# A change to a kernel

A Trainium2 kernel in Tile. Each change is traced through the code before it is run; then its result is given, and at the end why.

## The inputs

From the reference program:

~~~python
D_MODEL = 2048
BATCH = 1
SEQ = 256
DEPTH = 1
D_MIX = D_MODEL
GM_GROUPS = 8
GM_DIM = 128
GM_WIDTH = GM_GROUPS * GM_DIM
CHUNK = 128
NA_HEADS = 16
HEAD_DIM = 64
NA_WIDTH = NA_HEADS * HEAD_DIM
IN_WIDTH = 2 * GM_WIDTH + 3 * NA_WIDTH
GRID_W = 64
NA_ROWS = 8
NA_COLS = 16
N_KEYS = 128
N_EXPERTS = N_KEYS * N_KEYS
PEER_HEADS = 8
PEER_QDIM = 256
PEER_QHALF = PEER_QDIM // 2
PEER_TOPK = 16
PEER_CHUNK = 128
ALPHA = (2.0 * DEPTH) ** 0.25
BETA = (8.0 * DEPTH) ** -0.25
LN_EPS = 1e-5
kernel_name = "hymba_gmlp_natten_peer_deepnorm"
_first_inputs = setup_inputs
_narrow_inputs = setup_inputs
~~~

The reference program's inputs, by name, type and shape:

~~~text
x: float32 [1, 256, 2048]
w_in: float32 [1, 2048, 5120]
b_in: float32 [1, 5120]
v_norm_g: float32 [1, 1024]
v_norm_b: float32 [1, 1024]
w_spatial: float32 [1, 8, 128, 128]
b_spatial: float32 [1, 8, 128]
rpb: float32 [1, 16, 15, 31]
w_out: float32 [1, 2048, 2048]
b_out: float32 [1, 2048]
ln1_g: float32 [1, 2048]
ln1_b: float32 [1, 2048]
peer_wq: float32 [1, 2048, 2048]
peer_subkeys: float32 [1, 8, 2, 128, 128]
peer_u: float32 [1, 16384, 2048]
peer_v: float32 [1, 16384, 2048]
ln2_g: float32 [1, 2048]
ln2_b: float32 [1, 2048]
~~~

## The kernel

This version passes the check below.

~~~python
from contextlib import ExitStack
import numpy as np
import concourse.bass as bass
import concourse.tile as tile
from concourse import mybir
from concourse._compat import with_exitstack
F32 = mybir.dt.float32
F32R = mybir.dt.float32r
I32 = mybir.dt.int32
BF16 = mybir.dt.bfloat16
U32 = mybir.dt.uint32
AF = mybir.ActivationFunctionType
OP = mybir.AluOpType
AX = mybir.AxisListType
P = 128
T = 256
D = 2048
KD = D // P
GRP = 8
NH = 16
HD = 64
PH = 8
TK = 16
NKEY = 128
ALPHA = 2.0 ** 0.25
EPS = 1e-5
LOW = -3.0e38
RAW_BUFS = 5
LOOK = 3
MORE = 4
DENSE = 3
CAP = (49, 28, 28)
FIRST = (0, CAP[0], CAP[0] + CAP[1])
NB = sum(CAP)
VBUFS = 5
NONE = 128.0 * 200
LAST = 3
HEAD = 3
KEPT1 = 2
EARLY = 0
VEC_PER_UNIT = 0.64
class Unit:
    __slots__ = ("mm", "pre", "post", "early", "dest", "src")
    def __init__(self, mm, pre=None, post=None, early=None, dest=None):
        self.mm, self.pre, self.post, self.early, self.dest = mm, pre, post, early, dest
@with_exitstack
def tile_encoder_block(ctx: ExitStack, tc: tile.TileContext, a, out):
    nc = tc.nc
    vec, act, pool, pe = nc.vector, nc.scalar, nc.gpsimd, nc.tensor
    const = ctx.enter_context(tc.tile_pool(name="const", bufs=1))
    xsp = ctx.enter_context(tc.tile_pool(name="xsp", bufs=1))
    rawp = ctx.enter_context(tc.tile_pool(name="rawp", bufs=RAW_BUFS))
    hlp = ctx.enter_context(tc.tile_pool(name="hlp", bufs=LOOK + 1))
    dram = ctx.enter_context(tc.tile_pool(name="dram", bufs=1, space=bass.MemoryType.DRAM))
    psp = ctx.enter_context(tc.tile_pool(name="psp", bufs=1, space=bass.MemoryType.PSUM))
    ctx.enter_context(tc.manual_schedule())
    def bank(i):
        return psp.tile([P, 512], F32, name=f"bank{i}", tag=f"bank{i}")
    def const_tile(shape, name, dt=F32):
        return const.tile(shape, dt, name=name, tag=name)
    def load_const(name, shape, src):
        t = const_tile(shape, name)
        pool.dma_start(t, src)
        return t
    def row_bcast(ap1d, n):
        return bass.AP(tensor=ap1d.tensor, offset=ap1d.offset, ap=[[0, P], [1, n]])
    loads, units = [], []
    fin = {"rest": [], "rest1": []}
    def add_stream(src, us):
        assert len(us) == 2 * src.shape[0]
        for i, u in enumerate(us):
            u.src = (0, len(loads) + i // 2, i % 2)
        for r in range(src.shape[0]):
            loads.append(src[r])
        units.extend(us)
    state = dict(split=0, mm=0, load=0, out=0)
    raws, HL = {}, {}
    vraws = {}
    lanes = {}
    posts = []
    def emit_load():
        r = state["load"]
        if r >= len(loads):
            return
        raws[r] = [rawp.tile([P, 1024], F32, name="raw", tag="raw"), 2]
        if r >= 2:
            nc.sync.dma_start(raws[r][0], loads[r])
        elif r == 1:
            for q, h in ((0, 0), (1, 0), (1, 1), (0, 1)):
                nc.sync.dma_start(raws[q][0][:, h * 512:(h + 1) * 512], loads[q][:, h * 512:(h + 1) * 512])
        state["load"] += 1
    def emit_split():
        n = state["split"]
        if n >= len(units):
            return
        if units[n].early:
            units[n].early()
        kind, r, h = units[n].src
        src = vraws if kind else raws
        raw = src[r][0][:, h * 512:(h + 1) * 512]
        if units[n].dest:
            H, L = units[n].dest()
        else:
            p = hlp
            if more:
                p = more["p"] if more["n"] > LOOK else hlp
                more["n"] = (more["n"] + 1) % (LOOK + 1 + MORE)
            H = p.tile([P, 512], F32R, name="H", tag="H")
            L = p.tile([P, 512], F32R, name="L", tag="L")
        if len(H.shape) == 3:
            raw = raw.rearrange("p (k t) -> p k t", t=T)
        act.activation(H, raw, AF.Copy)
        vec.tensor_tensor(L, raw, H.bitcast(F32), op=OP.subtract)
        HL[n] = (H, L)
        state["split"] += 1
        src[r][1] -= 1
        if src[r][1] == 0:
            del src[r]
            if kind:
                emit_values()
            else:
                emit_load()
    more = {}
    credit = {"v": 0.0}
    def step_lanes():
        credit["v"] = min(credit["v"] + VEC_PER_UNIT, VEC_PER_UNIT)
        for key in list(lanes):
            if key[:2] == "to" and credit["v"] <= -0.6:
                continue
            q = lanes[key]
            while q:
                try:
                    credit["v"] -= next(q[0]) or 0.0
                    break
                except StopIteration:
                    q.pop(0)
            if not q:
                del lanes[key]
    def add_bg(key, gen):
        lanes.setdefault(key, []).append(gen)
    def drain_lanes():
        while lanes:
            step_lanes()
    def flush_posts():
        now = posts[:]
        del posts[:]
        for f in now:
            f()
    def run_units(upto):
        while state["mm"] < upto:
            n = state["mm"]
            ahead = 0
            while state["split"] < len(units):
                u = units[state["split"]]
                if state["split"] > n and ahead == 2 or not u.dest and state["out"] > LOOK + (MORE if more else 0):
                    break
                state["out"] += not u.dest
                ahead += 1
                emit_split()
            u = units[n]
            if u.pre:
                u.pre()
            H, L = HL.pop(n)
            state["out"] -= not u.dest
            if u.mm:
                u.mm(H, L)
            flush_posts()
            if u.post:
                posts.append(u.post)
            state["mm"] += 1
            step_lanes()
    xs = {}
    def new_x():
        xs["X"] = xsp.tile([P, KD, 2, T], F32R, name="xHL", tag="xHL")
        xs["H"], xs["L"] = xs["X"][:, :, 0, :], xs["X"][:, :, 1, :]
    new_x()
    def stationary_units(bank_of, finish):
        st = {}
        us = []
        for j in range(4):
            def pre(j=j):
                if j == 0:
                    st["ps"] = bank_of()
            def mm(H, L, j=j):
                ps = st["ps"]
                for i in range(4):
                    k = 4 * j + i
                    h, l = H[:, i * P:(i + 1) * P], L[:, i * P:(i + 1) * P]
                    pe.matmul(ps, lhsT=h, rhs=xs["X"][:, k].rearrange("p j t -> p (j t)"),
                              start=k == 0, stop=False)
                    pe.matmul(ps[:, T:], lhsT=l, rhs=xs["H"][:, k, :], start=False, stop=k == KD - 1)
            us.append(Unit(mm, pre=pre, post=(lambda: finish(st.pop("ps"))) if j == 3 else None))
        return us
    def moving_unit(sH, sL, dst, first, last, tbs=(0, 1)):
        def mm(H, L):
            for tb in tbs:
                h, l, ps = sH(tb), sL(tb), dst(tb)
                pe.matmul(ps, lhsT=h, rhs=H, start=first, stop=False)
                pe.matmul(ps, lhsT=l, rhs=H, start=False, stop=False)
                pe.matmul(ps, lhsT=h, rhs=L, start=False, stop=last)
        return mm
    pre_stack = ExitStack()
    prem = pre_stack.enter_context(tc.tile_pool(name="prem", bufs=1))
    mixH = prem.tile([P, KD, T], F32R, name="mixH")
    mixL = prem.tile([P, KD, T], F32R, name="mixL")
    res = prem.tile([P, 2, D], F32, name="res")
    q_stack = ExitStack()
    preq = q_stack.enter_context(tc.tile_pool(name="preq", bufs=1))
    qT = preq.tile([P, GRP, T], F32, name="qT")
    kT = preq.tile([P, GRP, T], F32, name="kT")
    val = preq.tile([P, 2, 1024], F32, name="val")
    vg = preq.tile([P, 2, 1024], F32, name="vg")
    uT = preq.tile([P, GRP, T], F32, name="uT")
    wsT = preq.tile([P, GRP, P], F32, name="wsT")
    bsb = preq.tile([P, GRP, P], F32, name="bsb")
    vng = preq.tile([P, 1024], F32, name="vng")
    vnb = preq.tile([P, 1024], F32, name="vnb")
    rr = {"n": 0}
    free_banks = [0, 1, 2, 7]
    def next_bank():
        i = free_banks[rr["n"] % 4]
        rr["n"] += 1
        return bank(i)
    def halves(ps, then):
        t = const.tile([P, T], F32, name="half", tag="w", bufs=3)
        act.activation(t, ps[:, T:], AF.Copy)
        then(ps[:, :T], t)
    def q_finish(b):
        def f(ps):
            def add(p, t):
                vec.scalar_tensor_tensor(t, p, binT[:, b:b + 1], t, op0=OP.add, op1=OP.add)
                vec.tensor_scalar(qT[:, b, :], t, HD ** -0.5, None, op0=OP.mult)
            halves(ps, add)
        return f
    def k_finish(b):
        def f(ps):
            halves(ps, lambda p, t: vec.scalar_tensor_tensor(kT[:, b, :], p, binT[:, 8 + b:9 + b], t,
                                                             op0=OP.add, op1=OP.add))
            if b == 0:
                add_bg("att1", pause(4))
            for h in range(2):
                add_bg("att%d" % h, attention(h, 2 * b + h))
        return f
    def u_finish(b):
        def f(ps):
            halves(ps, lambda p, t: vec.tensor_tensor(uT[:, b, :], p, t, op=OP.add))
            posts.append(lambda: act.activation(uT[:, b, :], uT[:, b, :], AF.Gelu, bias=binT[:, 16 + b:17 + b],
                                                scale=1.0))
        return f
    def moving_units(cg, dest, after):
        st = {}
        us = []
        def fin():
            for tb in range(2):
                vec.tensor_tensor(dest(tb), st[tb], st["b"], op=OP.add)
            if after:
                after()
        for k in range(KD):
            def pre(k=k):
                if k == 0:
                    st[0], st[1] = next_bank(), next_bank()
                    st["b"] = preq.tile([P, 512], F32, name="brow", tag="brow", bufs=1)
                    nc.sync.dma_start(st["b"], row_bcast(a["b_row"][cg], 512))
            us.append(Unit(
                moving_unit(lambda tb, k=k: xs["H"][:, k, tb * P:(tb + 1) * P],
                            lambda tb, k=k: xs["L"][:, k, tb * P:(tb + 1) * P],
                            lambda tb: st[tb], k == 0, k == KD - 1),
                pre=pre, post=fin if k == KD - 1 else None))
        return us
    def ln_scale(st, n):
        mv = const.tile([P, 2], F32, name="mv", tag="mv", bufs=2)
        vec.bn_aggr(mv, st[:, :n, :])
        sd = const.tile([P, 1], F32, name="sd", tag="sd", bufs=2)
        act.activation(sd, mv[:, 1:2], AF.Sqrt, bias=epst, scale=1.0)
        rs = const.tile([P, 1], F32, name="rs", tag="rs", bufs=2)
        vec.reciprocal(rs, sd)
        return mv, rs
    att_stack = ExitStack()
    attp = att_stack.enter_context(tc.tile_pool(name="attp", bufs=2))
    biases = {}
    def load_bias(h):
        if h < NH and h not in biases:
            t = attp.tile([P, 2, T], F32, name="abias", tag="abias", bufs=3)
            nc.sync.dma_start(t, a["bias"][h])
            biases[h] = t
    def attention(lane, h):
        j, o = h // 2, HD * (h % 2)
        sb, tb_ = (3, 4) if lane == 0 else (5, 6)
        load_bias(h)
        bt = biases[h]
        sc = bank(sb)
        for qb in range(2):
            pe.matmul(sc[:, qb * T:(qb + 1) * T], lhsT=qT[o:o + HD, j, qb * P:(qb + 1) * P],
                      rhs=kT[o:o + HD, j, :], start=True, stop=True)
        yield
        s2 = attp.tile([P, 2, T], F32, name="s2", tag="s2")
        mx = attp.tile([P, 2], F32, name="mx", tag="mx")
        sm = attp.tile([P, 2], F32, name="sm", tag="sm")
        for qb in range(2):
            vec.tensor_tensor_reduce(out=s2[:, qb, :], in0=sc[:, qb * T:(qb + 1) * T], in1=bt[:, qb, :],
                                     scale=1.0, scalar=LOW, op0=OP.add, op1=OP.max, accum_out=mx[:, qb:qb + 1])
        nm = attp.tile([P, 2], F32, name="nm", tag="nm")
        vec.tensor_scalar(nm, mx, -1.0, None, op0=OP.mult)
        load_bias(h + 2)
        yield
        for qb in range(2):
            act.activation(s2[:, qb, :], s2[:, qb, :], AF.Exp, bias=nm[:, qb:qb + 1], scale=1.0,
                           accum_out=sm[:, qb:qb + 1])
        yield
        rc = attp.tile([P, 2], F32, name="rc", tag="rc")
        vec.reciprocal(rc, sm)
        for qb in range(2):
            vec.tensor_scalar(s2[:, qb, :], s2[:, qb, :], rc[:, qb:qb + 1], None, op0=OP.mult)
        yield
        tp = bank(tb_)
        for qb in range(2):
            for kb in range(2):
                pe.transpose(tp[:, kb * T + qb * P:kb * T + (qb + 1) * P], s2[:, qb, kb * P:(kb + 1) * P], ident)
        yield
        pT = attp.tile([P, 2, T], F32, name="pT", tag="pT")
        act.activation(pT.rearrange("p k q -> p (k q)"), tp, AF.Copy)
        yield
        pv = bank(tb_)
        for kb in range(2):
            pe.matmul(pv[o:o + HD, :T], lhsT=val[:, kb, h * HD:(h + 1) * HD], rhs=pT[:, kb, :],
                      start=kb == 0, stop=kb == 1)
        yield
        act.activation(mixH[o:o + HD, GRP + j, :], pv[o:o + HD, :T], AF.Copy)
        yield
        vec.tensor_tensor(mixL[o:o + HD, GRP + j, :], pv[o:o + HD, :T],
                          mixH[o:o + HD, GRP + j, :].bitcast(F32), op=OP.subtract)
    def pause(n):
        for _ in range(n):
            yield
    def v_norm():
        for tb in range(2):
            act.activation(vg[:, tb, :], vg[:, tb, :], AF.Gelu)
        yield
        yield
        mr = []
        for tb in range(2):
            st = const.tile([P, 2, 6], F32, name="bst", tag="bst", bufs=2)
            for c in range(2):
                vec.bn_stats(st[:, c, :], vg[:, tb, c * 512:(c + 1) * 512])
                yield
            mr.append(ln_scale(st, 2))
        for tb in range(2):
            mv, rs = mr[tb]
            for c in range(2):
                s = slice(c * 512, (c + 1) * 512)
                vec.scalar_tensor_tensor(vg[:, tb, s], vg[:, tb, s], mv[:, 0:1], vng[:, s],
                                         op0=OP.subtract, op1=OP.mult)
                yield
                vec.scalar_tensor_tensor(vg[:, tb, s], vg[:, tb, s], rs, vnb[:, s], op0=OP.mult, op1=OP.add)
                yield
        yield from pause(12)
        for g in range(GRP):
            yield from spatial(g)
    def spatial(g):
        ps = bank(5 + g % 2)
        for n in range(2):
            pe.matmul(ps[:, n * P:(n + 1) * P], lhsT=vg[:, n, g * P:(g + 1) * P], rhs=wsT[:, g, :],
                      start=True, stop=True)
        yield
        sv = attp.tile([P, 2, P], F32, name="sv", tag="sv")
        vec.tensor_tensor(sv, ps[:, :T].rearrange("p (n q) -> p n q", n=2),
                          bsb[:, None, g, :].to_broadcast([P, 2, P]), op=OP.add)
        mx = attp.tile([P, T], F32, name="mixraw", tag="mixraw")
        vec.tensor_tensor(mx, sv.rearrange("p n q -> p (n q)"), uT[:, g, :], op=OP.mult)
        yield
        act.activation(mixH[:, g, :], mx, AF.Copy)
        yield
        vec.tensor_tensor(mixL[:, g, :], mx, mixH[:, g, :].bitcast(F32), op=OP.subtract)
        yield
    mixps = {}
    def wout_units(dcs, held=0):
        us = []
        for k in range(KD):
            keep = k >= KD - held
            for dc in dcs:
                def pre(k=k, dc=dc):
                    if k == 0:
                        for tb in range(2):
                            mixps[tb, dc] = bank((0, 1, 2, 7, 3, 4, 5, 6)[dc * 2 + tb])
                def mm(H, L, k=k, dc=dc, keep=keep):
                    def part(tbs):
                        moving_unit(lambda tb: mixH[:, k, tb * P:(tb + 1) * P],
                                    lambda tb: mixL[:, k, tb * P:(tb + 1) * P],
                                    lambda tb: mixps[tb, dc], k == 0, k == KD - 1, tbs)(H, L)
                    if keep:
                        part((0,))
                        fin["rest1"].append(lambda: part((1,)))
                    else:
                        part((0, 1))
                us.append(Unit(
                    mm, pre=pre,
                    dest=(lambda k=k: [lnp.tile([P, 512], F32R, name="%s%d" % (q, k)) for q in ("wH", "wL")]) if keep else None,
                    post=(lambda dc=dc: add_bg("mix", mix_done(dc))) if k == KD - 1 and not held else None))
        return us
    def mix_done(dc, tbs=(0, 1)):
        for tb in tbs:
            s = res[:, tb, dc * 512:(dc + 1) * 512]
            vec.tensor_tensor(s, mixps[tb, dc], s, op=OP.add)
            yield
            vec.bn_stats(x1st[tb][:, dc, :], s)
            yield
    x1st = {}
    scores = {}
    top = {}
    got = {}
    seen = {}
    def wq_finish(b):
        def f(ps):
            qs = topp.tile([P, T], F32, name="qs", tag="qs", bufs=2)
            halves(ps, lambda p, t: vec.tensor_tensor(qs, p, t, op=OP.add))
            def later():
                yield
                sp = bank(6)
                for tb in range(2):
                    pe.matmul(sp[:, tb * P:(tb + 1) * P], lhsT=qs[:, tb * P:(tb + 1) * P], rhs=subT[:, b, :],
                              start=True, stop=True)
                yield
                act.activation(scores["s"][:, :, b, :], sp[:, :T].rearrange("p (t n) -> p t n", t=2), AF.Copy)
                if b % 2 == 1:
                    for tb in range(2):
                        add_bg("topk", topk(tb, b // 2))
                yield
            add_bg("score", later())
        return f
    def count_seen(tb, h, c, A, B):
        yield from pause(5)
        for k in range(PH):
            pe.matmul(seen[tb][:, :NKEY], lhsT=A[:, k, :], rhs=B[:, k, :], start=h == 0 and c == 0 and k == 0,
                      stop=h == PH - 1 and c == 1 and k == PH - 1)
        got["seen"] = got.get("seen", 0) + 1
        yield
    def topk(tb, h):
        def tile_(shape, name, dt=F32):
            return topp.tile(shape, dt, name=name, tag="%s%d" % (name, tb), bufs=1)
        tv, ti, tif = tile_([P, 2, TK], "tv"), tile_([P, 2, TK], "ti", U32), tile_([P, 2, TK], "tif")
        for p in range(2):
            s = scores["s"][:, tb, 2 * h + p, :]
            s2 = tile_([P, NKEY], "s2k")
            vec.max(tv[:, p, 0:8], s)
            vec.max_index(ti[:, p, 0:8], tv[:, p, 0:8], s)
            vec.match_replace(out=s2, in_to_replace=tv[:, p, 0:8], in_values=s, imm_value=LOW)
            yield 0.7
            vec.max(tv[:, p, 8:16], s2)
            vec.max_index(ti[:, p, 8:16], tv[:, p, 8:16], s2)
            yield 0.5
        vec.tensor_copy(tif, ti)
        cand, cand2 = tile_([P, TK, TK], "cand"), tile_([P, TK * TK], "cand2")
        vec.tensor_tensor(cand, tv[:, 0, :, None].to_broadcast([P, TK, TK]),
                          tv[:, 1, None, :].to_broadcast([P, TK, TK]), op=OP.add)
        yield 0.45
        cf = cand.rearrange("p a b -> p (a b)")
        best = top["best"][:, tb, h, :]
        pos = tile_([P, TK], "pos", U32)
        vec.max(best[:, 0:8], cf)
        vec.max_index(pos[:, 0:8], best[:, 0:8], cf)
        yield 0.7
        vec.match_replace(out=cand2, in_to_replace=best[:, 0:8], in_values=cf, imm_value=LOW)
        vec.max(best[:, 8:16], cand2)
        yield 0.7
        vec.max_index(pos[:, 8:16], best[:, 8:16], cand2)
        pp = tile_([P, 2, TK], "pp", U32)
        vec.tensor_scalar(pp[:, 0, :], pos, 4, None, op0=OP.logical_shift_right)
        vec.tensor_scalar(pp[:, 1, :], pos, 15, None, op0=OP.bitwise_and)
        pf = tile_([P, 2, TK], "pf")
        vec.tensor_copy(pf, pp)
        yield 0.65
        for p in range(2):
            oh = cand if p == 0 else cand2.rearrange("p (a b) -> p a b", b=TK)
            vec.tensor_tensor(oh, pf[:, p, :, None].to_broadcast([P, TK, TK]),
                              iota[:, None, 0:TK].to_broadcast([P, TK, TK]), op=OP.is_equal)
            vec.tensor_tensor(oh, oh, tif[:, p, None, :].to_broadcast([P, TK, TK]), op=OP.mult)
            yield 0.7
            vec.tensor_reduce(top["i%d" % p][:, tb, h, :], oh, axis=AX.X, op=OP.add)
            yield 0.35
        if tb not in seen:
            seen[tb] = bank((2, 7)[tb])
        for c in range(2):
            s = slice(c * PH, (c + 1) * PH)
            A, B = [topp.tile([P, PH, NKEY], BF16, name="hot%d" % p, tag="hot%d" % p, bufs=4) for p in range(2)]
            for p, o in enumerate((A, B)):
                vec.tensor_tensor(o, iota[:, None, :].to_broadcast([P, PH, NKEY]),
                                  top["i%d" % p][:, tb, h, s, None].to_broadcast([P, PH, NKEY]), op=OP.is_equal)
                yield 1.1
            add_bg("seen", count_seen(tb, h, c, A, B))
            yield
        got[h] = got.get(h, 0) + 1
        if got[h] == 2:
            add_bg("gate", gate_head(h))
    tab = [dram.tile([NKEY * P + 1, 2 * P], F32, name="tab%d" % tb) for tb in range(2)]
    gate, put, hput = {}, {}, {0: [], 1: []}
    def after(i, js):
        for j in js:
            tc.add_manual_dep(i, j.name, mybir.DependencyInfo(mybir.DependencyClass.Sync, mybir.DependencyReason.DATA),
                              reason="the table's order")
    def apart(tb, i):
        tc.declare_no_dep(i, group="tab%d" % tb, reason="places that differ")
        tc.add_to_no_dep_group("tab%d" % tb, i)
        return i
    def zero_table():
        z = preq.tile([P, T], F32, name="zero", tag="zero")
        pool.memset(z, 0.0)
        for tb in range(2):
            nc.sync.dma_start(tab[tb][0:1, :], z[0:1, :])
        for c in range(16):
            for tb in range(2):
                yield from pause(4)
                nc.sync.dma_start(tab[tb][1 + c * 1024:1 + (c + 1) * 1024, 0:P].rearrange("(p r) t -> p r t", r=8),
                                  z[:, None, 0:P].to_broadcast([P, 8, P]))
    def gate_head(h):
        b = top["best"][:, :, h, :]
        e = topp.tile([P, 2, TK], F32, name="ge", tag="ge", bufs=2)
        vec.tensor_tensor(e, b, b[:, :, 0:1].to_broadcast([P, 2, TK]), op=OP.subtract)
        act.activation(e, e, AF.Exp)
        pl = topp.tile([P, 2, TK], F32, name="pl", tag="pl", bufs=2)
        for tb in range(2):
            vec.tensor_scalar(pl[:, tb], top["i0"][:, tb, h, :], float(2 * P), tcol, op0=OP.mult, op1=OP.add)
        vec.scalar_tensor_tensor(gate["i"][:, :, h, :], top["i1"][:, :, h, :], float(2 * P * P), pl, op0=OP.mult, op1=OP.add)
        yield
        sm = topp.tile([P, 2], F32, name="gs", tag="gs", bufs=2)
        vec.tensor_reduce(sm, e, axis=AX.X, op=OP.add)
        vec.reciprocal(sm, sm)
        vec.tensor_tensor(gate["g"][:, :, h, :], e, sm[:, :, None].to_broadcast([P, 2, TK]), op=OP.mult)
        yield
        now = {0: [], 1: []}
        for k in range(TK):
            for tb in range(2):
                i = apart(tb, pool.indirect_dma_start(
                    out=tab[tb].rearrange("e (t o) -> (e t) o", o=1),
                    out_offset=bass.IndirectOffsetOnAxis(ap=gate["i"][:, tb, h, k:k + 1], axis=0),
                    in_=gate["g"][:, tb, h, k:k + 1], in_offset=None, compute_op=OP.add).ins)
                now[tb].append(i)
        for tb in range(2):
            after(now[tb][0], put.get(tb, []))
            put[tb] = now[tb]
        top["done"] = top.get("done", 0) + 1
    def u_finish_block(b):
        def f(ps):
            held = {}
            def add(p, t):
                vec.tensor_tensor(t, p, t, op=OP.add)
                held["t"] = t
            halves(ps, add)
            def gelu():
                s = upp.tile([P, T], F32, name="hs", tag="hs", bufs=3)
                act.activation(s, held["t"], AF.Gelu)
                for tb in range(2):
                    hput[tb].append(apart(tb, nc.scalar.dma_start(tab[tb][1 + b * P:1 + (b + 1) * P, P:],
                                                                  s[:, tb * P:(tb + 1) * P]).ins))
                if b == NKEY - 1:
                    more_tabs()
            posts.append(gelu)
        return f
    lists = {}
    def make_lists():
        f = lp.tile([P, 2, NKEY], F32, name="f")
        for tb in range(2):
            vec.tensor_scalar(f[:, tb, :], seen[tb][:, :NKEY], 0.0, None, op0=OP.is_gt)
        vec.memset(f[:, :, :DENSE], 0.0)
        cls = lp.tile([P, 3, NKEY], BF16, name="cls")
        vec.tensor_tensor(cls[:, 0, :], f[:, 0, :], f[:, 1, :], op=OP.mult)
        for j in range(2):
            vec.tensor_tensor(cls[:, 1 + j, :], f[:, j, :], cls[:, 0, :], op=OP.subtract)
        yield 1.4
        yield
        sums = bank(2)
        for k in range(3):
            pe.matmul(sums[:, k * P:(k + 1) * P], lhsT=cls[:, k, :], rhs=ones, start=True, stop=True)
        yield
        tot = lp.tile([P, 3, P], BF16, name="tot")
        act.activation(tot.rearrange("p k b -> p (k b)"), sums[:, :3 * P], AF.Copy)
        yield
        yield
        place, count = bank(3), bank(7)
        for k in range(3):
            s = slice(k * P, (k + 1) * P)
            pe.matmul(place[:, s], lhsT=less, rhs=cls[:, k, :], start=True, stop=False)
            pe.matmul(place[:, s], lhsT=tot[:, k, :], rhs=less, start=False, stop=True)
        for k in range(3):
            pe.matmul(count[:, 16 * k:16 * k + 16], lhsT=tot[:, k, :], rhs=ones[:, :16], start=True, stop=True)
        yield
        w = [lp.tile([P, NKEY], F32, name="w%d" % k) for k in range(3)]
        for k in range(3):
            vec.scalar_tensor_tensor(w[k], place[:, k * P:(k + 1) * P], 128.0 * FIRST[k] - NONE, cls[:, k, :],
                                     op0=OP.add, op1=OP.mult)
        yield 0.9
        vec.tensor_tensor(w[0], w[0], w[1], op=OP.add)
        vec.scalar_tensor_tensor(w[0], w[0], NONE, w[2], op0=OP.add, op1=OP.add)
        wi, ws = [lp.tile([P, NKEY], I32, name="wi%d" % k) for k in range(2)], w[1:]
        vec.tensor_copy(wi[0], w[0])
        yield 0.7
        vec.tensor_scalar(wi[1], wi[0], 127, None, op0=OP.bitwise_and)
        vec.tensor_copy(ws[1], wi[1])
        vec.tensor_scalar(wi[0], wi[0], 7, None, op0=OP.logical_shift_right)
        vec.tensor_copy(ws[0], wi[0])
        yield 0.8
        over = lp.tile([P, 3], F32, name="over")
        for k in range(3):
            vec.tensor_scalar(over[:, k:k + 1], count[:, 16 * k:16 * k + 1], 128.0 * CAP[k], None, op0=OP.is_gt)
        om = lp.tile([P, 1], F32, name="om")
        vec.tensor_reduce(om, over, axis=AX.X, op=OP.max)
        vec.tensor_copy(lists["over"], om)
        yield 0.6
        col, row = ws
        L = bank(6)
        hot = {}
        def one_hot(b):
            A = lp.tile([P, P], BF16, name="hotA", tag="hotA", bufs=10)
            B = lp.tile([P, 2, NB], BF16, name="hotB", tag="hotB", bufs=10)
            vec.tensor_scalar(A, iota, row[:, b:b + 1], None, op0=OP.is_equal)
            vec.tensor_scalar(B[:, 0, :], iota[:, :NB], col[:, b:b + 1], rank, op0=OP.is_equal, op1=OP.mult)
            vec.tensor_scalar(B[:, 1, :], iota[:, :NB], col[:, b:b + 1], float(b), op0=OP.is_equal, op1=OP.mult)
            hot[b] = A, B
        for i in range(DENSE, NKEY + 8):
            if i < NKEY:
                one_hot(i)
            b = i - 8
            if b >= DENSE:
                A, B = hot.pop(b)
                pe.matmul(L[:, :2 * NB], lhsT=A, rhs=B.rearrange("p j c -> p (j c)"), start=b == DENSE, stop=b == NKEY - 1)
            yield 0.9
        la = lp.tile([P, NB], F32, name="la")
        act.activation(la, L[:, :NB], AF.Copy)
        yield
        lf = lp.tile([P, NB], F32, name="lf")
        vec.scalar_tensor_tensor(lf, L[:, NB:2 * NB], 128.0, la, op0=OP.mult, op1=OP.add)
        vec.tensor_scalar(lf, lf, float(NKEY * P), None, op0=OP.min)
        vec.tensor_copy(lists["tab"], lf)
        vec.tensor_scalar(lists["val"], lf, -1.0, 0.0, op0=OP.add, op1=OP.max)
        lists["ready"] = True
    def order():
        both, one, two = [[(h, FIRST[k] + c) for c in range(CAP[k])] for k, h in enumerate(((0, 1), (0,), (1,)))]
        seq = [((0, 1), -1 - b) for b in range(DENSE)]
        one = [x for y in zip(one, two) for x in y]
        m = len(both) - LAST
        for i in range(m):
            seq.append(both[i])
            seq += one[len(one) * i // m:len(one) * (i + 1) // m]
        return seq + both[m:]
    SEQ = order()
    vst = dict(load=0, tab=0, w=0)
    tabs, W, yps = {}, {}, {}
    def column(n, which):
        c = SEQ[n][1]
        return bass.IndirectOffsetOnAxis(ap=lists[which][:, c:c + 1], axis=0)
    def emit_values():
        n = vst["load"]
        if n >= len(SEQ):
            return
        vst["load"] += 1
        t = vp.tile([P, D], F32, name="vraw", tag="vraw", bufs=VBUFS)
        vraws[n] = [t, 4]
        b = -1 - SEQ[n][1]
        if b >= 0:
            nc.sync.dma_start(t, a["pv"][b * P:(b + 1) * P, :])
        else:
            pool.indirect_dma_start(out=t, out_offset=None, in_=a["pv"], in_offset=column(n, "val"))
    def emit_tab():
        n = vst["tab"]
        vst["tab"] += 1
        t = tabs[n] = vp.tile([P, 2, 2 * P], F32, name="tb", tag="tb", bufs=4)
        b = -1 - SEQ[n][1]
        for tb in SEQ[n][0]:
            if b >= 0:
                after(nc.sync.dma_start(t[:, tb, :], tab[tb][1 + b * P:1 + (b + 1) * P, :]).ins, put[tb] + [hput[tb][b]])
            else:
                assert len(hput[tb]) == NKEY
                i = pool.indirect_dma_start(out=t[:, tb, :], out_offset=None, in_=tab[tb], in_offset=column(n, "tab")).ins
                if n == DENSE:
                    after(i, put[tb] + hput[tb])
    def more_tabs():
        while vst["tab"] < min(vst["w"] + 3, len(SEQ)) and (SEQ[vst["tab"]][1] < 0 or len(hput[1]) == NKEY):
            emit_tab()
    def w_steps(n):
        hs = SEQ[n][0]
        s = slice(hs[0], hs[-1] + 1)
        def product():
            t = tabs[n]
            vec.tensor_tensor(t[:, s, P:], t[:, s, :P], t[:, s, P:], op=OP.mult)
        def high():
            W[n] = vp.tile([P, 2, 2, P], F32R, name="w", tag="wv", bufs=4)
            act.activation(W[n][:, 0, s, :], tabs[n][:, s, P:], AF.Copy)
        def low():
            vec.tensor_tensor(W[n][:, 1, s, :], tabs.pop(n)[:, s, P:], W[n][:, 0, s, :].bitcast(F32), op=OP.subtract)
            vst["w"] = n + 1
            more_tabs()
        return product, high, low
    def v_units():
        us = []
        places = [(n, dc) for n in range(len(SEQ) - LAST) for dc in range(4)]
        places += [(n, dc) for dc in range(4) for n in range(len(SEQ) - LAST, len(SEQ))]
        seen = set()
        todo = [[] for _ in places]
        def kept(i):
            if i < RAW_BUFS:
                t = rawp.tile([P, 1024], F32R, name="raw", tag="raw")
                return t[:, :512], t[:, 512:]
            return [endp.tile([P, 512], F32R, name="%s%d" % (q, i)) for q in "HL"]
        for n, dc in places:
            hs = SEQ[n][0]
            def pre(n=n, dc=dc):
                if n == 0:
                    for tb in range(2):
                        yps[tb, dc] = bank((4, 5, 6, 7, 2, 3, 0, 1)[dc * 2 + tb])
            def mm(H, L, n=n, dc=dc, hs=hs):
                def part(tb):
                    w = W[n]
                    moving_unit(lambda tb: w[:, 0, tb, :], lambda tb: w[:, 1, tb, :],
                                lambda tb: yps[tb, dc], n == 0, n == len(SEQ) - 1, (tb,))(H, L)
                part(hs[0])
                if n >= len(SEQ) - LAST:
                    fin["rest"].append((n, dc, lambda: part(1)))
                elif hs == (0, 1):
                    part(1)
            u = Unit(mm, pre=pre, dest=(lambda i=len(us) - len(places) + 4 * LAST: kept(i)) if n >= len(SEQ) - LAST else None,
                     post=(lambda dc=dc: fin["y"](dc)) if n == len(SEQ) - 1 else None)
            u.src = (1, n, dc)
            if n not in seen:
                seen.add(n)
                for back, f in zip((3, 1, 0), w_steps(n)):
                    todo[max(len(us) - back, 0)].append(f)
            us.append(u)
        for u, fs in zip(us, todo):
            u.early = (lambda fs=fs: [f() for f in fs]) if fs else None
        return us
    def interleave(blocks):
        us = [u for js in zip(*blocks[:HEAD]) for u in js]
        return us + [u for b in blocks[HEAD:] for u in b]
    def x_units(j):
        r = []
        for i in range(2):
            s = slice(4 * j + 2 * i, 4 * j + 2 * i + 2)
            r.append(Unit(None, dest=lambda s=s: [xs[q][:, s, :] for q in "HL"]))
        return r
    us = []
    for cg in range(2):
        us += moving_units(cg, lambda tb, cg=cg: vg[:, tb, cg * 512:(cg + 1) * 512],
                           (lambda: add_bg("vnorm", v_norm())) if cg == 1 else None)
    for j in range(4):
        add_stream(a["xT"][j:j + 1], x_units(j))
        add_stream(a["wv"][2 * j:2 * j + 2], us[4 * j:4 * j + 4])
    units[1:4] = [units[2], units[3], units[1]]
    add_stream(a["wv"][8:], us[16:])
    add_stream(a["wu"], [u for b in range(8) for u in stationary_units(next_bank, u_finish(b))])
    add_stream(a["wval"], [u for cg in range(2)
                           for u in moving_units(2 + cg, lambda tb, cg=cg: val[:, tb, cg * 512:(cg + 1) * 512], None)])
    add_stream(a["wqk"], [u for b in range(8) for fin in (q_finish(b), k_finish(b))
                          for u in stationary_units(next_bank, fin)])
    n_in = len(units)
    add_stream(a["wout01"], wout_units([0, 1]))
    for dc in (2, 3):
        add_stream(a["wout%d" % dc], wout_units([dc], KEPT1 if dc == 3 else 0))
    n_w1 = len(units)
    us = interleave([stationary_units(lambda b=b: bank((4, 3, 5)[b % 3]), wq_finish(b)) for b in range(16)])
    for i, u in enumerate(us[:EARLY]):
        u.dest = lambda i=i: [lnp.tile([P, 512], F32R, name="%s%d" % (q, i)) for q in ("qH", "qL")]
    add_stream(a["wq"], us)
    n_wq = len(units)
    add_stream(a["ut"], [u for b in range(NKEY) for u in stationary_units(lambda b=b: bank((0, 1, 4)[b % 3]), u_finish_block(b))])
    n_u = len(units)
    units.extend(v_units())
    n_v = len(units)
    for _ in range(RAW_BUFS):
        emit_load()
    ident = const_tile([P, P], "ident")
    iota = const_tile([P, P], "iota", BF16)
    dif = preq.tile([P, P], I32, name="dif", tag="dif")
    pool.iota(dif, pattern=[[1, P]], base=0, channel_multiplier=-1)
    pool.iota(iota, pattern=[[1, P]], base=0, channel_multiplier=0, allow_small_or_imprecise_dtypes=True)
    vec.tensor_scalar(ident, dif, 0.0, None, op0=OP.is_equal)
    less, ones = const_tile([P, P], "less", BF16), const_tile([P, P], "ones", BF16)
    vec.tensor_scalar(less, dif, 0.0, None, op0=OP.is_gt)
    vec.memset(ones, 1.0)
    tcol, rank = const_tile([P, 1], "tcol"), const_tile([P, 1], "rank")
    pool.iota(tcol, pattern=[[1, 1]], base=2 * P, channel_multiplier=1, allow_small_or_imprecise_dtypes=True)
    pool.iota(rank, pattern=[[1, 1]], base=1, channel_multiplier=1, allow_small_or_imprecise_dtypes=True)
    epst = const_tile([P, 1], "epst")
    vec.memset(epst, EPS)
    binT = load_const("binT", [P, 24], a["b_inT"])
    g1T = load_const("g1T", [P, KD], a["ln1_gT"])
    b1T = load_const("b1T", [P, KD], a["ln1_bT"])
    def prepare():
        yield from pause(10)
        nc.sync.dma_start(vng, row_bcast(a["vn_g"], 1024))
        yield from pause(6)
        nc.sync.dma_start(vnb, row_bcast(a["vn_b"], 1024))
        yield from pause(6)
        nc.sync.dma_start(wsT, a["w_sT"])
        yield from pause(6)
        nc.sync.dma_start(bsb.rearrange("p g q -> p (g q)"), row_bcast(a["b_s"], GRP * P))
        yield from pause(12)
        for tb in range(2):
            nc.sync.dma_start(res[:, tb, :], a["x"][tb * P:(tb + 1) * P, :])
            yield from pause(6)
        for h in range(2):
            load_bias(h)
        for c in range(4):
            s = slice(c * 512, (c + 1) * 512)
            br = preq.tile([P, 512], F32, name="brow2", tag="brow2", bufs=1)
            nc.sync.dma_start(br, row_bcast(a["b_out"][s], 512))
            yield from pause(5)
            for tb in range(2):
                vec.scalar_tensor_tensor(res[:, tb, s], res[:, tb, s], ALPHA, br, op0=OP.mult, op1=OP.add)
                yield
    add_bg("prep", prepare())
    add_bg("zero", zero_table())
    run_units(n_in)
    for tb in range(2):
        x1st[tb] = const.tile([P, 4, 6], F32, name="x1st%d" % tb, tag="x1st%d" % tb)
    run_units(n_in + 16)
    drain_lanes()
    att_stack.close()
    q_stack.close()
    lnp_stack = ExitStack()
    lnp = lnp_stack.enter_context(tc.tile_pool(name="lnp", bufs=1))
    run_units(n_w1 - 4)
    warm = const.tile([P, 1], F32, name="warm", tag="warm")
    act.activation(warm, epst, AF.Sqrt)
    run_units(n_w1)
    flush_posts()
    drain_lanes()
    new_x()
    x1d = dram.tile([P, 2, D], F32, name="x1d")
    for _ in mix_done(3, (0,)):
        pass
    mr = {0: ln_scale(x1st[0], 4)}
    nm = const.tile([P, 1], F32, name="nm1", tag="nm1")
    vec.scalar_tensor_tensor(nm, mr[0][0][:, 0:1], -1.0, mr[0][1], op0=OP.mult, op1=OP.mult)
    for c in range(4):
        s = slice(c * 512, (c + 1) * 512)
        act.activation(res[:, 0, s], res[:, 0, s], AF.Identity, bias=nm, scale=mr[0][1])
    for f in fin["rest1"]:
        f()
    for _ in mix_done(3, (1,)):
        pass
    mr[1] = ln_scale(x1st[1], 4)
    def ln1_norm(c):
        s = slice(c * 512, (c + 1) * 512)
        vec.tensor_scalar(res[:, 1, s], res[:, 1, s], mr[1][0][:, 0:1], mr[1][1], op0=OP.subtract, op1=OP.mult)
    def ln1_split(c):
        x1 = lnp.tile([P, 4, T], F32, name="x1", tag="x1", bufs=2)
        for h in range(2):
            ps = bank((0, 1, 2, 7)[(2 * c + h) % 4])
            for i in range(2):
                k = 4 * c + 2 * h + i
                for tb in range(2):
                    pe.transpose(ps[:, i * T + tb * P:i * T + (tb + 1) * P], res[:, tb, k * P:(k + 1) * P], ident)
            for i in range(2):
                k = 4 * c + 2 * h + i
                if i:
                    vec.tensor_scalar(x1[:, 2 * h + i, :], ps[:, i * T:(i + 1) * T], g1T[:, k:k + 1], b1T[:, k:k + 1],
                                      op0=OP.mult, op1=OP.add)
                else:
                    act.activation(x1[:, 2 * h + i, :], ps[:, i * T:(i + 1) * T], AF.Identity, bias=b1T[:, k:k + 1],
                                   scale=g1T[:, k:k + 1])
        for h in range(2):
            s, d = slice(2 * h, 2 * h + 2), slice(4 * c + 2 * h, 4 * c + 2 * h + 2)
            act.activation(xs["H"][:, d, :], x1[:, s, :], AF.Copy)
            vec.tensor_tensor(xs["L"][:, d, :], x1[:, s, :], xs["H"][:, d, :].bitcast(F32), op=OP.subtract)
    ln1_norm(0)
    for c in range(4):
        if c < 3:
            ln1_norm(c + 1)
        ln1_split(c)
        if c:
            run_units(n_w1 + HEAD * c)
    pool.dma_start(x1d, res)
    lnp_stack.close()
    pre_stack.close()
    up_stack = ExitStack()
    upp = up_stack.enter_context(tc.tile_pool(name="upp", bufs=1))
    more.update(p=up_stack.enter_context(tc.tile_pool(name="more", bufs=MORE)), n=0)
    gate["g"] = upp.tile([P, 2, PH, TK], F32, name="gate_g")
    gate["i"] = upp.tile([P, 2, PH, TK], U32, name="gate_i")
    for n, dt in (("tab", U32), ("val", U32)):
        lists[n] = upp.tile([P, NB], dt, name="list_" + n)
    lists["over"] = upp.tile([P, 1], I32, name="list_over")
    top_stack = ExitStack()
    topp = top_stack.enter_context(tc.tile_pool(name="topp", bufs=1))
    scores["s"] = topp.tile([P, 2, 16, NKEY], F32, name="scores")
    subT = topp.tile([P, 16, NKEY], F32, name="subT")
    pool.dma_start(subT, a["subT"])
    for n in ("best", "i0", "i1"):
        top[n] = topp.tile([P, 2, PH, TK], F32, name="top_" + n)
    run_units(n_wq)
    while top.get("done", 0) < PH or got.get("seen", 0) < 4 * PH:
        run_units(state["mm"] + 1)
    top_stack.close()
    vp_stack = ExitStack()
    vp = vp_stack.enter_context(tc.tile_pool(name="vp", bufs=1))
    lp_stack = ExitStack()
    lp = lp_stack.enter_context(tc.tile_pool(name="lp", bufs=1))
    add_bg("tolist", make_lists())
    while not lists.get("ready"):
        run_units(state["mm"] + 1)
    lp_stack.close()
    for _ in range(VBUFS):
        emit_values()
    more_tabs()
    run_units(n_u)
    y_st = {tb: const.tile([P, 4, 6], F32, name="yst%d" % tb, tag="x1st%d" % tb) for tb in range(2)}
    ys = {}
    def y_done(dc, tb):
        s = slice(dc * 512, (dc + 1) * 512)
        vec.scalar_tensor_tensor(ys["y"][:, tb, s], x1b[:, tb, s], ALPHA, yps[tb, dc], op0=OP.mult, op1=OP.add)
        yield
        vec.bn_stats(y_st[tb][:, dc, :], ys["y"][:, tb, s])
        yield
    def ln2(tb, spread):
        y, g2r, b2r = ys["y"], ys["g"], ys["b"]
        mv, rs = ln_scale(y_st[tb], 4)
        yield
        nm = const.tile([P, 1], F32, name="nm2", tag="nm2", bufs=2)
        vec.scalar_tensor_tensor(nm, mv[:, 0:1], -1.0, rs, op0=OP.mult, op1=OP.mult)
        for c in range(4):
            s = slice(c * 512, (c + 1) * 512)
            yc = y[:, tb, s]
            if c < spread:
                act.activation(yc, yc, AF.Identity, bias=nm, scale=rs)
                pool.tensor_tensor(yc, yc, g2r[:, s], op=OP.mult)
                pool.tensor_tensor(yc, yc, b2r[:, s], op=OP.add)
            else:
                vec.scalar_tensor_tensor(yc, yc, mv[:, 0:1], g2r[:, s], op0=OP.subtract, op1=OP.mult)
                vec.scalar_tensor_tensor(yc, yc, rs, b2r[:, s], op0=OP.mult, op1=OP.add)
            (nc.scalar if c % 2 else nc.sync).dma_start(out[tb * P:(tb + 1) * P, s], yc)
            yield
    def residual():
        yield from pause(24)
        for c in range(4):
            s = slice(c * 512, (c + 1) * 512)
            for j, n in enumerate(("ln1_g", "ln1_b")):
                pool.dma_start(gb1[:, j, s], row_bcast(a[n][s], 512))
                yield from pause(5)
            for tb in range(2):
                pool.dma_start(x1b[:, tb, s], x1d[:, tb, s])
                yield from pause(5)
        for tb in range(2):
            for c in range(4):
                s = slice(c * 512, (c + 1) * 512)
                for j, op in enumerate((OP.mult, OP.add)):
                    yield from pause(11)
                    vec.tensor_tensor(x1b[:, tb, s], x1b[:, tb, s], gb1[:, j, s], op=op)
        ys["y"] = gb1
        for c in range(4):
            s = slice(c * 512, (c + 1) * 512)
            for q in "gb":
                pool.dma_start(ys[q][:, s], row_bcast(a["ln2_" + q][s], 512))
                yield from pause(5)
    def y_ready(dc):
        add_bg("y", y_done(dc, 0))
    fin["y"] = y_ready
    run_units(n_u + 4 * DENSE)
    end_stack = ExitStack()
    endp = end_stack.enter_context(tc.tile_pool(name="endp", bufs=1))
    ends = xsp.tile([P, 2, 2, D], F32, name="yx", tag="xHL")
    gb1, x1b = ends[:, 0], ends[:, 1]
    ys["g"], ys["b"] = [endp.tile([P, D], F32, name=n) for n in ("g2r", "b2r")]
    add_bg("residual", residual())
    run_units(n_v - 4)
    act.activation(warm, epst, AF.Sqrt)
    run_units(n_v)
    flush_posts()
    add_bg("y", ln2(0, 2))
    rest = sorted(fin["rest"], key=lambda x: (x[1], x[0]))
    for i, (n, dc, f) in enumerate(rest):
        f()
        step_lanes()
        if i % LAST == LAST - 1 and dc < 3:
            add_bg("y", y_done(dc, 1))
    drain_lanes()
    for _ in y_done(3, 1):
        pass
    for _ in ln2(1, 1):
        pass
    flag = nc.values_load(lists["over"][0:1, 0:1], min_val=0, max_val=1)
    with tc.If(flag > 0):
        y = ys["y"]
        vec.memset(y, 0.0)
        with tc.For_i(0, NKEY, 1) as i:
            t = vp.tile([P, D], F32, name="vraw", tag="vraw", bufs=VBUFS)
            nc.sync.dma_start(t, a["pv"].rearrange("(b p) d -> b p d", p=P)[bass.ds(i, 1)].rearrange("a p d -> p (a d)"))
            g = vp.tile([P, 2, 2 * P], F32, name="tb", tag="tb", bufs=4)
            for tb in range(2):
                nc.sync.dma_start(g[:, tb, :], tab[tb][1:, :].rearrange("(b p) w -> b p w", p=P)[bass.ds(i, 1)]
                                  .rearrange("a p w -> p (a w)"))
            w = vp.tile([P, 2, 2, P], F32R, name="w", tag="wv", bufs=4)
            vec.tensor_tensor(g[:, :, P:], g[:, :, :P], g[:, :, P:], op=OP.mult)
            act.activation(w[:, 0, :, :], g[:, :, P:], AF.Copy)
            vec.tensor_tensor(w[:, 1, :, :], g[:, :, P:], w[:, 0, :, :].bitcast(F32), op=OP.subtract)
            for dc in range(4):
                s = slice(dc * 512, (dc + 1) * 512)
                H = hlp.tile([P, 512], F32R, name="H", tag="H")
                L = hlp.tile([P, 512], F32R, name="L", tag="L")
                act.activation(H, t[:, s], AF.Copy)
                vec.tensor_tensor(L, t[:, s], H.bitcast(F32), op=OP.subtract)
                for tb in range(2):
                    ps = bank(dc * 2 + tb)
                    moving_unit(lambda tb: w[:, 0, tb, :], lambda tb: w[:, 1, tb, :], lambda tb: ps, True, True, (tb,))(H, L)
                    vec.tensor_tensor(y[:, tb, s], y[:, tb, s], ps, op=OP.add)
        for tb in range(2):
            for dc in range(4):
                s = slice(dc * 512, (dc + 1) * 512)
                vec.scalar_tensor_tensor(y[:, tb, s], x1b[:, tb, s], ALPHA, y[:, tb, s], op0=OP.mult, op1=OP.add)
                vec.bn_stats(y_st[tb][:, dc, :], y[:, tb, s])
            for _ in ln2(tb, 0):
                pass
    end_stack.close()
    vp_stack.close()
    up_stack.close()
def _layout(i):
    f = np.ascontiguousarray
    x = i["x"].reshape(T, D)
    w_in, b_in = i["w_in"][0], i["b_in"][0]
    r = {}
    r["x"] = f(x)
    r["xT"] = f(x.T.reshape(4, 4, P, T).transpose(0, 2, 1, 3)).reshape(4, P, 1024)
    def stream(u):
        return f(u.reshape(-1, 2, P, 512).transpose(0, 2, 1, 3)).reshape(-1, P, 1024)
    def blocks(w, interleaved=False):
        n = w.shape[1] // P
        u = w.reshape(4, 4, P, n, P).transpose(3, 0, 2, 1, 4).reshape(n, 4, P, 512)
        if interleaved:
            head = u[:HEAD].transpose(1, 0, 2, 3).reshape(-1, P, 512)
            u = np.concatenate([head, u[HEAD:].reshape(-1, P, 512)])
        return stream(u)
    def columns(w):
        return w.reshape(KD, P, -1, 512).transpose(2, 0, 1, 3)
    qk = w_in[:, 2048:4096].reshape(D, 2, GRP, P).transpose(0, 2, 1, 3).reshape(D, 2048)
    r["wqk"] = blocks(qk)
    r["wval"] = stream(columns(w_in[:, 4096:5120]))
    r["wv"] = stream(columns(w_in[:, 1024:2048]))
    r["wu"] = blocks(w_in[:, :1024])
    r["b_inT"] = f(np.concatenate([b_in[2048:4096], b_in[:1024]]).reshape(24, P).T)
    r["b_row"] = f(np.concatenate([b_in[1024:2048], b_in[4096:5120]]).reshape(4, 512))
    r["vn_g"], r["vn_b"] = f(i["v_norm_g"][0]), f(i["v_norm_b"][0])
    r["w_sT"] = f(i["w_spatial"][0].transpose(2, 0, 1))
    r["b_s"] = f(i["b_spatial"][0].reshape(GRP * P))
    t = np.arange(T)
    row, col = t // 64, t % 64
    cs = np.clip(col - 8, 0, 48)
    ro = row[None, :] - row[:, None] + 7
    co = col[None, :] - col[:, None] + 15
    inside = (col[None, :] >= cs[:, None]) & (col[None, :] < cs[:, None] + 16)
    bias = i["rpb"][0][:, ro, np.clip(co, 0, 30)]
    bias[:, ~inside] = -1.0e30
    r["bias"] = f(bias.reshape(NH, 2, P, T).transpose(0, 2, 1, 3))
    wo = i["w_out"][0].reshape(KD, P, 4, 512).transpose(0, 2, 1, 3)
    r["wout01"], r["wout2"], r["wout3"] = stream(wo[:, :2]), stream(wo[:, 2]), stream(wo[:, 3])
    r["b_out"] = f(i["b_out"][0])
    r["ln1_g"], r["ln1_b"] = f(i["ln1_g"][0]), f(i["ln1_b"][0])
    r["ln1_gT"], r["ln1_bT"] = f(i["ln1_g"][0].reshape(KD, P).T), f(i["ln1_b"][0].reshape(KD, P).T)
    r["ln2_g"], r["ln2_b"] = f(i["ln2_g"][0]), f(i["ln2_b"][0])
    r["wq"] = blocks(i["peer_wq"][0], True)
    r["subT"] = f(i["peer_subkeys"][0].reshape(16, NKEY, P).transpose(2, 0, 1))
    u = i["peer_u"][0].reshape(P, NKEY, 2, 8, P).transpose(1, 2, 4, 3, 0)
    r["ut"] = f(u).reshape(2 * NKEY, P, 1024)
    r["pv"] = f(i["peer_v"][0].reshape(P, NKEY, D).transpose(1, 0, 2)).reshape(NKEY * P, D)
    return r
def kernel(**inputs):
    import concourse.bacc as bacc
    from concourse.bass_utils import run_bass_kernel_spmd
    arrays = _layout({k: np.asarray(v) for k, v in inputs.items()})
    nc = bacc.Bacc("TRN2", target_bir_lowering=False, num_devices=1)
    a = {n: nc.dram_tensor("in_" + n, v.shape, mybir.dt.from_np(v.dtype), kind="ExternalInput").ap()
         for n, v in arrays.items()}
    out = nc.dram_tensor("out_y", (T, D), F32, kind="ExternalOutput").ap()
    with tile.TileContext(nc) as tc:
        tile_encoder_block(tc, a, out)
    r = run_bass_kernel_spmd(nc, [{"in_" + n: v for n, v in arrays.items()}], core_ids=[0])
    return r.results[0]["out_y"].reshape(1, T, D)
~~~

## The check

Each version is built for the chip and then run in the instruction-level simulator with its race detector on. The run must end, and the outputs must be finite and agree with the reference within bounds. A version can fail by a data race, a semaphore race, a deadlock, NaN or inf, wrong values, a read of memory that it has not written, or a refusal by the build. The simulator fills memory that was never written with NaN and refuses most reads of bytes that still belong to an earlier tile. Tile gives a tile its slot at its first write; tiles of one tag take their slots in the order in which the code first writes them, while other ready work may be reordered; a deadlock over slots is found when the kernel is built.

## Change 1, to the kernel above

~~~diff
--- before.py
+++ after.py
@@ -414,7 +414,7 @@
             qs = topp.tile([P, T], F32, name="qs", tag="qs", bufs=2)
             halves(ps, lambda p, t: vec.tensor_tensor(qs, p, t, op=OP.add))
             def later():
-                yield
+                yield from pause(4)
                 sp = bank(6)
                 for tb in range(2):
                     pe.matmul(sp[:, tb * P:(tb + 1) * P], lhsT=qs[:, tb * P:(tb + 1) * P], rhs=subT[:, b, :],
@@ -506,9 +506,10 @@
         pool.memset(z, 0.0)
         for tb in range(2):
             nc.sync.dma_start(tab[tb][0:1, :], z[0:1, :])
+        yield from pause(56)
         for c in range(16):
             for tb in range(2):
-                yield from pause(4)
+                yield from pause(3)
                 nc.sync.dma_start(tab[tb][1 + c * 1024:1 + (c + 1) * 1024, 0:P].rearrange("(p r) t -> p r t", r=8),
                                   z[:, None, 0:P].to_broadcast([P, 8, P]))
     def gate_head(h):
@@ -566,7 +567,7 @@
         for j in range(2):
             vec.tensor_tensor(cls[:, 1 + j, :], f[:, j, :], cls[:, 0, :], op=OP.subtract)
         yield 1.4
-        yield
+        yield from pause(5)
         sums = bank(2)
         for k in range(3):
             pe.matmul(sums[:, k * P:(k + 1) * P], lhsT=cls[:, k, :], rhs=ones, start=True, stop=True)
~~~

### Trace

1. The hunks, in order.
   - Hunk 1: in `wq_finish`'s `later()`, `yield` becomes `yield from pause(4)`. It delays the reader of `qs` (tag "qs", `bufs=2`), the PSUM tile `bank(6)` and the write to `scores["s"]`.
   - Hunk 2: `zero_table` gets `pause(56)` first and `pause(3)` per DMA. It touches `z` in `preq` and the DRAM `tab`.
   - Hunk 3: `make_lists` gets `pause(5)` before `sums = bank(2)`.

2. Lane rate for hunk 1. `step_lanes` takes one `next` from the "score" lane per unit, and "score" is one list, run head first. On `StopIteration` the next generator takes its first step in the same unit. The old `later` had 3 yields, so 3 units each. The new one has 4 + 1 + 1 = 6. Its matmul sits at the fifth step; before, it sat at the second.

3. Rate of production, counting wq units from 0. `interleave` zips the first `HEAD = 3` blocks, so blocks 0, 1, 2 end at units 9, 10, 11. Block b of 3 or more ends at 4b+3. A post runs in the next unit's `flush_posts()`, so `qs` is written at units 10, 11, 12, and then at 4b+4: 16, 20, ..., 64. In each unit the flush precedes `step_lanes()`.

4. Old timing: matmul b is emitted at the end of unit 11+3b.
   - `qs` 0 is read at unit 11 and `qs` 2 is written at unit 12.
   - `qs` 1 is read at 14 and `qs` 3 is written at 16.
   - `qs` 13 is read at 50 and `qs` 15 is written at 64.
   
   Each reader comes before the write that reuses its slot, the first by a single unit.

5. New timing: matmul b is emitted at unit 14+6b.
   - First trip: `qs` 2 is written at 12, while `qs` 0 is read at 14.
   - Middle: `qs` 6 is written at 28, while `qs` 4 is read at 38.
   - Last: `qs` 15 is written at 64, while `qs` 13 is read at 92.
   
   From `qs` 2 on, the code writes a third tile of a two-slot tag before the reader that frees the first. The gap grows by two units per block.

6. Does the wait merely delay, or close a cycle? At `qs` 2, the splits for units 13 and 14 may already have been issued, since `emit_split` runs ahead. That trip could resolve.

   At `qs` 6 it cannot in code order. `vec.tensor_tensor(qs, p, t, op=OP.add)` waits for the release of `qs` 4, hence for the PE matmul emitted at unit 38. With `more` filled, the limit `state["out"] > LOOK + (MORE if more else 0)` lets about eight splits be outstanding. The L splits for units near 37 and 38 therefore stand behind that add on VectorE, and the stationary matmuls of those units stand before the wanted matmul on PE.

   A second link does not need the splits. Block 9 starts at unit 36 in bank 4, as `(4, 3, 5)[b % 3]` gives for blocks 6 and 9. Bank 4 is free only after the same add reads `p` of block 6. PE stops at unit 36, and the matmul at 38 is behind it.

7. Could reordering rescue it? The matmul on `qs` 4 depends only on `qs`, `subT` and `bank(6)`, so a scheduler free to move it up could break the cycle. The kernel enters `tc.manual_schedule()`, whose body is not printed; its name and the interleaving by hand point to code order. The Trainium skill's TensorE page keeps matmuls in program order and lets only weight loads go ahead, so the hardware offers no escape.

8. Hunk 2. The lane now lasts 56 + 32·3 = 152 steps against 128. The units before `n_in` number 40 + 24 + 32 + 32 + 64 = 192, and `drain_lanes()` precedes `q_stack.close()`. So `z` outlives its DMAs and the table is zeroed before any add is emitted. This one closes.

9. Hunk 3. `sums = bank(2)` follows the `is_gt` reads of `seen[0]` in code, and only idle steps are added. Is there still room in the u stream?
   - `topk` starts at about unit 22, and 16 calls of 18 steps end near 310.
   - The counts end near 316.
   - `make_lists` takes about 207 units, ending near 523.
   - The wq and u units total 64 + 512 = 576, and splits reach the v units near 568.
   
   The delay fits.

10. Weighing. Hunks 2 and 3 look harmless. Hunk 1 makes the "score" lane slower (6 units) than its producer (4 units), so two `qs` slots are exhausted at block 2, and by block 6 VectorE and PE should wait on each other. No data is overwritten, since the slot wait holds. The forecast is a slot deadlock found at the build, with the remaining doubt lying in how freely the unseen scheduler may reorder.

Verdict before the run: it deadlocks (chance of passing: 6 in 100).

### Result

The version deadlocked.

~~~text
DeadlockException: Deadlock detected!
Tile qs_4146 (needed by I-4149, InstTensorTensor from kernel.py::415) is waiting for a slot of tag 'qs' (without tag= or offset=, a tile's tag is its name) of pool 'topp' (bufs=2); all of that tag's slots are held by qs_4019, qs_4076.
Tile raw_4172 (needed by I-4173, InstDMACopy from kernel.py::87) is waiting for a slot of tag 'raw' (without tag= or offset=, a tile's tag is its name) of pool 'rawp' (bufs=5); all of that tag's slots are held by raw_4008, raw_4039, raw_4065, raw_4100, raw_4135.
Tile bank5_4279 (needed by I-4280, InstMatmult from kernel.py::189) is waiting for a slot of tag 'bank5' (without tag= or offset=, a tile's tag is its name) of pool 'psp' (bufs=1); all of that tag's slots are held by bank5_4067.
Tile H_4297 (needed by I-4299, InstActivation from kernel.py::112) is waiting for a slot of tag 'H' (without tag= or offset=, a tile's tag is its name) of pool 'more' (bufs=4); all of that tag's slots are held by H_4154, H_4168, H_4189, H_4205.
If the tiles on a line above must be live at the same time, raise bufs= for their tag or give some of them another tag.
  line 1072, in kernel: with tile.TileContext(nc) as tc:
~~~

## Trying a fix

Steps 5 and 6 found it, one block late: by creation order, qs_4146 is likely `qs` 5, qs_4019 and qs_4076 `qs` 3 and 4, and bank5_4067 and bank5_4279 blocks 5 and 8. The matmul on `qs` 3 follows block 8's in unit 32. raw and H wait behind.

~~~diff
--- before.py
+++ after.py
@@ -412,5 +412,5 @@
     def wq_finish(b):
         def f(ps):
-            qs = topp.tile([P, T], F32, name="qs", tag="qs", bufs=2)
+            qs = topp.tile([P, T], F32, name="qs", tag="qs", bufs=7)
             halves(ps, lambda p, t: vec.tensor_tensor(qs, p, t, op=OP.add))
             def later():
~~~

With seven slots, `qs` 15 at unit 64 reuses the slot of `qs` 8, whose matmul comes at unit 62; earlier reuses have more room. All pauses stay. Five more slots cost 5 KiB per partition. The pools then open hold roughly 150 KiB against about 208, so space should suffice. The later `topk` calls or the moved table zeroing might hide a second fault, but their order looks sound. Chance of passing: 90 in 100.

The patched version passed the check.

The run confirms that seven slots remove the deadlock; the patched version was not run on a chip. The patch cures the fault: every `qs` slot's reader now comes before the write that reuses it. It gives up 5 KiB per partition and no part of the change. `pause(2)` with `bufs=3` would match the four-unit blocks, untested, at the price of part of the delay. Hunks 2 and 3 passed only together with it.

## Why change 1 failed

A tile of a full tag is written only after the last use of an earlier one, so that use must not stand behind anything waiting for the write. The build's slot rule and the code order that this kernel's `tc.manual_schedule()` keeps give this. Before the change `later()` took three units, fewer than the four between later blocks, and even the first three blocks were read before their slots were reused.

On a chip. The build stops while the instructions are being ordered, so no program exists and nothing reaches a chip.

The trace in hindsight. The forecast was right. Step 5 decided it, with step 6 naming the kind of bank link. Step 4 is false in "matmul b is emitted at the end of unit 11+3b" and "`qs` 13 is read at 50": `qs` 13 is written only at 56, so it is read at 57; from block 7 the old unit is 4b+5. Step 8 is false in "40 + 24 + 32 + 32 + 64 = 192": the units are 40 + 32 + 32 + 64 = 168, still above 152. Step 7 guessed at `manual_schedule()`; the message settles that no reordering rescued it. The patched version keeps hunks 2 and 3 and passes, so neither fails it there, though no run tested either alone.

To carry over. When pauses are added to a generator in a shared background lane, compare its steps per item with the producer's units per item, then find the first tile whose slot is freed only by an instruction that stands, in its engine's order, behind one that waits, through a bank or any other chain, on that tile's own write.
